# A change to a kernel

A Trainium2 kernel in raw Bass. Each change is traced through the code before it is run; then its result is given, and at the end why.

## The inputs

From the reference program:

~~~python
D_MODEL = 1024
BATCH = 1
SEQ = 1024
DEPTH = 1
CTX_LEN = 256
GRID_W = 64
D_MIX = D_MODEL
D_LRU = D_MIX // 2
LRU_BLOCKS = 8
LRU_BLOCK_W = D_LRU // LRU_BLOCKS
CONV_W = 4
LRU_C = 8.0
GLA_HEADS = 4
D_GLA_V = D_MIX - D_LRU
D_GLA_K = D_GLA_V // 2
GLA_DK = D_GLA_K // GLA_HEADS
GLA_DV = D_GLA_V // GLA_HEADS
GATE_RANK = 16
GATE_TAU = 16.0
GLA_CHUNK = 64
N_EXPERTS = 32
TOP_K = 4
D_EXPERT = D_MODEL
SWIGLU_LIMIT = 7.0
SWIGLU_ALPHA = 1.702
MOE_BLOCK = 128
N_MOD = 6
DEEPNORM_ALPHA = (2.0 * DEPTH) ** 0.25
DEEPNORM_BETA = (8.0 * DEPTH) ** -0.25
LN_EPS = 1e-5
RMS_EPS = 1e-6
SPLIT_SIZES = (D_LRU, D_LRU, D_GLA_K, D_GLA_K, D_GLA_V, D_GLA_V, GATE_RANK)
D_IN = sum(SPLIT_SIZES)
SPLIT_POINTS = tuple(sum(SPLIT_SIZES[:i + 1]) for i in range(len(SPLIT_SIZES) - 1))
kernel_name = "hymba_rglru_gla_moe_dit_layer"
f32 = jnp.float32
~~~

The reference program's inputs, by name, type and shape:

~~~text
x: float32 [1, 1024, 1024]
c: float32 [1, 1024]
ctx: float32 [1, 256, 1024]
c_ctx: float32 [1024]
w_ada: float32 [1, 1024, 6144]
b_ada: float32 [1, 6144]
w_in: float32 [1, 1024, 2576]
conv_w: float32 [1, 4, 512]
conv_b: float32 [1, 512]
lru_wa: float32 [1, 2, 8, 64, 64]
lru_ba: float32 [1, 2, 512]
lru_wx: float32 [1, 2, 8, 64, 64]
lru_bx: float32 [1, 2, 512]
lru_lam: float32 [1, 2, 512]
gla_wa: float32 [1, 2, 16, 256]
gla_ba: float32 [1, 2, 256]
gla_norm_g: float32 [1, 512]
w_out: float32 [1, 1024, 1024]
ln1_g: float32 [1, 1024]
ln1_b: float32 [1, 1024]
w_router: float32 [1, 1024, 32]
b_router: float32 [1, 32]
w_gate: float32 [1, 32, 1024, 1024]
b_gate: float32 [1, 32, 1024]
w_up: float32 [1, 32, 1024, 1024]
b_up: float32 [1, 32, 1024]
w_down: float32 [1, 32, 1024, 1024]
b_down: float32 [1, 32, 1024]
ln2_g: float32 [1, 1024]
ln2_b: float32 [1, 1024]
~~~

## The kernel

This version passes the check below. Parts that the changes do not touch are left out, as marked.

~~~python
import math
from contextlib import ExitStack
import concourse.bass as bass
from concourse import mybir
ALU = mybir.AluOpType
ACT = mybir.ActivationFunctionType
AX_X = mybir.AxisListType.X
F32 = mybir.dt.float32
I32 = mybir.dt.int32
U32 = mybir.dt.uint32
P = 128
BANK = 512
ds = bass.ds
class Chain:
    def __init__(self, eng, sem):
        self.eng, self.sem, self.n = eng, sem, 0
    def link(self, ins):
        self.n += 1
        ins.then_inc(self.sem, 1)
        self.eng.wait_ge(self.sem, self.n)
def layer(nc, x, c, ctx, c_ctx, w_ada, b_ada, w_in, conv_w, conv_b, lru_wa, lru_ba, lru_wx, lru_bx,
          lru_lam, gla_wa, gla_ba, gla_norm_g, w_out, ln1_g, ln1_b, w_router, b_router, w_gate,
          b_gate, w_up, b_up, w_down, b_down, ln2_g, ln2_b, out):
    SEQ, D = x.shape[1], x.shape[2]
# ... lines 25 to 28 left out
    KD = D // P
    NT, NTC = SEQ // P, CTX // P
    D_LRU = conv_w.shape[2]
    JL = D_LRU // P
# ... lines 33 to 38 left out
    NE, TOPK = w_router.shape[2], 4
# ... lines 40 to 42 left out
    HT, QR = 64, 32
    QW = D // 4
    MAXJ = NE - 1 + SEQ * TOPK // P
    OUTER, INNER = 16, 4
# ... lines 47 to 53 stand in the diff
    NOTOKEN = 1 << 20
    segs_all = [(0, 512), (512, 1024), (1024, L)]
    segs_lat = segs_all[:2]
    h2_dram = nc.dram_tensor("h2_rows", [SEQ, D], F32).ap()
    acc_dram = nc.dram_tensor("stream_rows", [SEQ, D], F32).ap()
    tab_dram = nc.dram_tensor("job_table", [P, NC], I32).ap()
    ctxs = ExitStack()
    with ctxs:
        def sb(name, shape, dt=F32):
            return ctxs.enter_context(nc.sbuf_tensor(name, shape, dt))
        def sem(name):
            return ctxs.enter_context(nc.semaphore(name))
        ident = sb("ident", [P, P])
# ... lines 67 to 71 left out
        adarow = sb("adarow", [P, 4, D])
# ... lines 73 to 76 left out
        tab = sb("tab", [1, NC * TROWS], I32)
        C_C, C_CTX, C_BADA, C_CONVW, C_CONVB = 0, 8, 16, 32, 48
        C_BA, C_BX, C_LAM, C_GBA, C_GN, NPAR = 52, 60, 68, 76, 80, 84
        AW = 45056
        arena = sb("arena", [P, AW])
        def reg(off, *shape):
            n = 1
            for s in shape:
                n *= s
            assert off + n <= AW
            v = arena[:, off:off + n]
            if len(shape) == 2:
                v = v.rearrange("p (a b) -> p a b", a=shape[0])
            if len(shape) == 3:
                v = v.rearrange("p (a b c) -> p a b c", a=shape[0], b=shape[1])
            if len(shape) == 4:
                v = v.rearrange("p (a b c d) -> p a b c d", a=shape[0], b=shape[1], c=shape[2])
            return v
# ... lines 95 to 198 left out
        ring = [reg(2048 * q, 2, D) for q in range(GUP + DNP)]
        o = O_X1 + 8192
        xg = reg(o, D); o += 1024
        xT = reg(o, KD, P); o += 1024
        gb = reg(o, D); o += 1024
        ub = reg(o, D); o += 1024
# ... lines 205 to 214 stand in the diff
        late = reg(0, 3, D)
        late_sum, late_neg, late_sq, late_std, late_r, late_id = (
            lw[:, c:c + 4] for c in (1816, 1820, 1824, 1828, 1832, 1836))
        late_id = late_id.bitcast(U32)
# ... lines 219 to 230 stand in the diff
        vch, ach, pch = sem("vector_chain"), sem("scalar_chain"), sem("pool_chain")
# ... lines 232 to 264 left out
        tab_col, moe_clear, mod_turned = sem("tab_col"), sem("moe_clear"), sem("mod_turned")
# ... lines 266 to 277 stand in the diff
        d_ln2, ln2_scaled, fin_ready, fin_stored = (
            sem("d_ln2"), sem("ln2_scaled"), sem("fin_ready"), sem("fin_stored"))
        row_mid, row_sq = sem("row_mid"), sem("row_sq")
        late_in, late_out = sem("late_in"), sem("late_out")
        JB = 5
# ... lines 283 to 292 left out
        for n, (kind, j, c0, w) in enumerate(tiles):
# ... lines 294 to 341 left out
        def half(ap):
# ... lines 343 to 348 left out
        def settle(eng):
            eng.sem_inc(settled, 1)
# ... lines 351 to 365 left out
        def _(sp):
            wada_v = w_ada[0].rearrange("(k p) n -> p k n", p=P)
            for j in range(4):
                sp.dma_start(wada1[j], wada_v[:, 2 * j:2 * j + 2, 0:4 * BANK]).then_inc(d_wada[j], 16)
# ... lines 370 to 399 left out
            sp.dma_start(ada_flat, b_ada[0:1, 2 * D:6 * D].partition_broadcast(P).rearrange("p a n -> p (a n)")).then_inc(d_bada, 16)
# ... lines 401 to 403 left out
            sp.dma_start(wv, win_v[:, :, CV:CV + BANK]).then_inc(d_wv, 16)
# ... lines 405 to 417 left out
            for i, v in enumerate((ln1_g, ln1_b)):
                sp.dma_start(ln1r[:, i], v.partition_broadcast(P).rearrange("p a n -> p (a n)")).then_inc(d_ln1, 16)
            sp.dma_start(wrt, w_router[0].rearrange("(k p) e -> p k e", p=P)).then_inc(d_rt, 16)
# ... lines 421 to 428 stand in the diff
                if t == NT:
                    sp.wait_ge(out_mm, 2 * NT)
                    gu_pieces(0, None)
# ... lines 432 to 445 left out
            sp.dma_start(tab[0:1, :], tab_dram[0:TROWS].rearrange("a b -> (a b)").unsqueeze(0)).then_inc(tab_ready, 16)
            sp.wait_ge(tab_ready, 32)
# ... lines 448 to 460 stand in the diff
            bias_rows(0)
            with sp.Fori(0, OUTER) as o4:
                live = sp.value_load(tab[0:1, ds(o4 * (INNER * NC) + J_LIVE, 1)], min_val=0, max_val=1)
                with sp.If(live > 0):
                    with sp.Fori(0, INNER) as i4:
                        u = o4 * INNER + i4
# ... lines 467 to 477 stand in the diff
                            with sp.If(u > 0):
                                spread = sp.value_load(tab[0:1, ds(u * NC + J_ORD, 1)], min_val=16, max_val=16 * NE)
                                sp.wait_ge(bdn_spread, spread)
                                settle(sp)
# ... lines 482 to 485 left out
            for t in range(NT):
                sp.wait_ge(fin_ready, t + 1)
# ... lines 488 to 529 stand in the diff
                for k in range(KD):
                    if k % 2 == 0 and sweep == sweeps[0]:
                        pe.wait_ge(d_dn[k // 2], order_)
                        if kind < 4:
                            settle(pe)
                    w = ring[GUP + k // 2][:, k % 2]
                    if sweep == "full":
                        for s in range(2):
                            mm = pe.matmul(ps[6 + s], aT[:, k, :], w[:, s * BANK:(s + 1) * BANK],
# ... lines 539 to 550 stand in the diff
                        mm.then_inc(dn_used, 1)
        def by_kind(eng, t, what):
            with eng.If(t > 2):
                with eng.If(t > 3):
                    what(4)
                with eng.Else():
                    what(3)
                eng.nop()
            with eng.Else():
                with eng.If(t == 2):
                    what(2)
                with eng.If(t == 1):
                    what(1)
                eng.nop()
        def job_row(eng, regs, row):
            eng.reg_load(regs, tab[0:1, ds(row * NC, len(regs))])
        def typ_of(eng, reg):
            return eng.snap(reg, min_val=0, max_val=4)
# ... lines 569 to 578 stand in the diff
            pe.wait_ge(d_par, 16 * 10)
            pe.transpose(ps[0][:, 0:NPAR], prow[0:NPAR, :], ident[0:NPAR, 0:NPAR]).then_inc(par_turned, 1)
# ... lines 581 to 760 left out
            def ranks(T):
                pe.wait_ge(sel_ready, T + 1)
                if T:
                    pe.matmul(ps[7][:, T * NE:(T + 1) * NE], ones[:, :], Mc[:, T - 1, :], start=True, stop=False,
                              skip_group_check=True)
                pe.matmul(ps[7][:, T * NE:(T + 1) * NE], tri[:, :], Mx[:, T, :], start=(T == 0), stop=True,
                          skip_group_check=True).then_inc(rank_mm, 1)
# ... lines 768 to 789 left out
            def first_rows(T):
                pe.wait_ge(list_in, T + 1)
                pe.matmul(ps[0][:, 0:TOPK], first_is[:, T, :], id1[:, T, :], start=(T == 0), stop=(T == NT - 1),
                          skip_group_check=True).then_inc(list_mm, 1)
# ... lines 794 to 831 left out
            pe.matmul(ps[7][:, NT * NE:(NT + 1) * NE], ones[:, :], Mc[:, NT - 1, :], start=True, stop=True,
                      skip_group_check=True).then_inc(rank_mm, 1)
# ... lines 834 to 836 left out
            pe.matmul(ps[0][:, TOPK:2 * TOPK], spread4, first4, start=True, stop=True,
                      skip_group_check=True).then_inc(list_mm, 1)
            def job_lists():
# ... lines 840 to 847 left out
                for t in range(4):
                    for p0, p1, _, _, _ in QUARTER:
                        mm = pe.matmul(ps[5][p0:p1, 2 * JOBS * t:2 * JOBS * (t + 1)], ident[:, QR * t:QR * (t + 1)],
                                       rows2[:, 0, :, :].rearrange("p j a -> p (j a)"), start=True, stop=True,
                                       skip_group_check=True)
                mm.then_inc(list_mm, 1)
                for p0, p1, _, _, _ in HALF:
                    mm = pe.matmul(ps[6][p0:p1, 0:2 * JOBS], ident[:, 0:HT],
# ... lines 856 to 884 stand in the diff
                                pe.reg_mov(to, of)
# ... lines 886 to 888 left out
        def _(act):
# ... lines 890 to 908 left out
            for j in (0, 2):
                act.copy(arow1[32 * j:32 * j + 2, :], ps[1][32 * j:32 * j + 2, :]).then_inc(arow1_ready, 1)
            act.wait_ge(ada1_ready, 1)
            for n in range(0, 24, 2):
# ... lines 913 to 915 left out
                act.activation(uT_out(n), uT_in(n), ACT.Identity,
                               bias=ada1[:, 0, k, who:who + 1], scale=ada1[:, 1, k, who:who + 1]).then_inc(uT_act, 1)
            def logit_size(pr, d):
# ... lines 919 to 924 left out
                for b, (s0, s1) in enumerate(segs_all):
                    act.wait_ge(z_min, n + b + 1)
                    act.activation(gBC[d][:, s0:s1], ps[JB + b][:, 0:s1 - s0], ACT.Abs, bias=gbias).then_inc(z_abs, 1)
            def log_term(pr, d):
# ... lines 929 to 932 left out
                act.activation(gBC[d], gBC[d], ACT.Ln, bias=1.0).then_inc(z_log, 1)
# ... lines 934 to 944 left out
            for what, i in plan:
# ... lines 946 to 959 left out
                if what in ("gate_r", "gate_i"):
# ... lines 961 to 967 left out
                    for b, (s0, s1) in enumerate(segs_all):
                        act.wait_ge(lru_mm, 3 * (2 * i + g) + b + 1)
                        act.activation((lB, lC)[g][:, s0:s1], ps[JB + b][:, 0:s1 - s0], ACT.Sigmoid,
                                       bias=par[:, (C_BA, C_BX)[g] + d * JL + j:(C_BA, C_BX)[g] + d * JL + j + 1]).then_inc(lru_sig, 1)
# ... lines 972 to 980 left out
                else:
                    kind, j, seg, n = jobs[i]
                    src = ps[i % JB]
                    if kind == "conv":
# ... lines 985 to 988 left out
                        act.activation(to, of, ACT.Identity,
                                       bias=par[:, C_CONVB + j:C_CONVB + j + 1],
                                       scale=par[:, C_CONVW + 2 * JL + j:C_CONVW + 2 * JL + j + 1]).then_inc(conv_started, 1)
                    elif by_act[i]:
# ... lines 993 to 1001 left out
                        else:
                            act.activation(grid_half(YT[:, JL + j], seg), half(src), ACT.Silu).then_inc(proj_act, 1)
# ... lines 1004 to 1023 left out
            def root(pr):
# ... lines 1025 to 1027 left out
                act.activation(ssq[:, :], ssq[:, :], ACT.Sqrt, scale=1.0 / DV, bias=eps_rms[:, :]).then_inc(rms_root, 1)
# ... lines 1029 to 1053 left out
            def std(n):
                act.wait_ge(var_ready, n + 1)
                act.activation(small[:, 48:49], small[:, 13:14], ACT.Sqrt, bias=eps_ln[:, :]).then_inc(std_ready, 1)
            act.wait_ge(mod_turned, 1)
            act.copy(mod2, ps[6][:, 2 * NE:2 * NE + 4 * KD].rearrange("p (s k a) -> p s k a", s=2, a=2)[:, :, :, 0]).then_inc(ada1_ready, 1)
            std(0)
            for T in range(NT):
# ... lines 1061 to 1066 left out
                for b in range(2 if T + 1 < NT else 1):
# ... lines 1068 to 1070 left out
                    for k in range(4 * b, 4 * b + 4):
                        mm = act.activation(h2T[:, k, :], ps[4 + b][:, (k % 4) * P:(k % 4 + 1) * P], ACT.Identity,
                                            bias=mod2[:, 0, k:k + 1], scale=mod2[:, 1, k:k + 1])
                    mm.then_inc(h2T_ready, 1)
                if T + 1 < NT:
# ... lines 1076 to 1082 stand in the diff
            job_row(act, [typ_c], 1)
# ... lines 1084 to 1086 left out
            def row_mean(T):
                act.wait_ge(row_mid, 2 * T + 1)
                act.activation(ln_neg[:, T:T + 1], ln_sum[:, T:T + 1], ACT.Copy, scale=-1.0 / D).then_inc(row_mid, 1)
            def row_squares(T):
                act.wait_ge(row_mid, 2 * T + 2)
                act.activation(sg, fin[:, T], ACT.Square, bias=ln_neg[:, T:T + 1], accum_out=ln_sq[:, T:T + 1]).then_inc(row_sq, 1)
            def row_std(T):
                act.wait_ge(row_sq, T + 1)
                act.activation(ln_std[:, T:T + 1], ln_sq[:, T:T + 1], ACT.Sqrt, scale=1.0 / D, bias=eps_ln[:, :]).then_inc(std_ready, 1)
            def late_stats(i):
# ... lines 1097 to 1099 left out
                act.activation(late_neg[:, i:i + 1], late_sum[:, i:i + 1], ACT.Copy, scale=-1.0 / D).then_inc(row_mid, 1)
                act.wait_ge(row_mid, n + 2)
                act.activation(sg, late[:, i], ACT.Square, bias=late_neg[:, i:i + 1], accum_out=late_sq[:, i:i + 1]).then_inc(row_sq, 1)
                act.wait_ge(row_sq, NT + i + 1)
                act.activation(late_std[:, i:i + 1], late_sq[:, i:i + 1], ACT.Sqrt, scale=1.0 / D, bias=eps_ln[:, :]).then_inc(std_ready, 1)
            def load_stream(u):
# ... lines 1106 to 1114 stand in the diff
                    act.dma_start(fin[:, t], acc_dram[t * P:(t + 1) * P, :]).then_inc(d_fin[t], 16)
            with act.Fori(0, OUTER) as o4:
                with act.If(typ_of(act, typ_p) + typ_of(act, typ_c) > 0):
                    with act.Fori(0, INNER) as i4:
                        u = o4 * INNER + i4
                        with act.If(typ_of(act, typ_p) + typ_of(act, typ_c) > 0):
# ... lines 1121 to 1130 stand in the diff
                                    late_stats(1)
                                    act.wait_ge(var_ready, NT + 1)
                                    act.activation(late_std[:, 2:3], mv[:, 1:2], ACT.Sqrt, bias=eps_ln[:, :]).then_inc(std_ready, 1)
                                act.nop()
                            with act.If(typ_of(act, typ_c) > 0):
                                act.wait_ge(g_biased, u + 1)
                                act.activation(sg, gb, ACT.Sigmoid, scale=SWIGLU).then_inc(sg_ready, 1)
                                with act.If(typ_of(act, typ_n) > 0):
                                    with act.If(typ_of(act, typ_m) < 1):
# ... lines 1140 to 1142 left out
                                        act.wait_ge(act_ready, u + 2)
# ... lines 1144 to 1157 left out
        def _(dve):
# ... lines 1159 to 1443 left out
            for t in range(NT):
# ... lines 1445 to 1462 left out
                for s in range(2):
                    q = slice(s * BANK, (s + 1) * BANK)
                    dve.wait_ge(out_mm, 2 * t + s + 1)
                    dve.tensor_tensor(yv[:, q], ps[2 * (t % 2) + s][:, :], adarow[:, 0, q], ALU.mult).then_inc(y_gated, 1)
# ... lines 1467 to 1481 left out
            mm.then_inc(h2T_ready, 1)
# ... lines 1483 to 1489 stand in the diff
                if kind in (1, 3):
                    mm = dve.tensor_copy(wcolq, row_w[:, 2 if kind == 1 else 3, ds(u, 1)])
                mm.then_inc(w_now, 1)
                dve.wait_ge(dn_used, u * DNP + DNP)
# ... lines 1494 to 1500 stand in the diff
                for p0, p1, c, b, n in parts:
                    mm = dve.scalar_tensor_tensor(out=yb[p0:p1, c:c + n], in0=yb[p0:p1, c:c + n],
                                                  scalar=(wcolq if c else wcol)[p0:p1],
                                                  in1=adarow[p0:p1, 3, b:b + n], op0=ALU.mult, op1=ALU.mult)
                mm.then_inc(y_dve, 1)
            def weigh_last(u, order_):
# ... lines 1507 to 1513 stand in the diff
            def normalise(T):
# ... lines 1515 to 1522 left out
            def finish(i, neg, op):
# ... lines 1524 to 1526 left out
                link(dve.reciprocal(late_r[:, i:i + 1], late_std[:, i:i + 1]))
# ... lines 1528 to 1546 stand in the diff
                dve.wait_ge(u_clipped, u + 1)
                dve.scalar_tensor_tensor(out=ub[:, w], in0=gb[:, w], scalar=LIMIT, in1=ub[:, w], op0=ALU.min,
                                         op1=ALU.mult).then_inc(ug_ready, 1)
                dve.wait_ge(sg_ready, u + 1)
# ... lines 1551 to 1556 stand in the diff
            r = lambda i: rt[:, i]
# ... lines 1558 to 1560 left out
            def cumulative(dst, src):
# ... lines 1562 to 1602 left out
            link(dve.tensor_tensor(tabc[:, J_FIRST:J_FIRST + 1], U[:, 11:12], U[:, 8:9], ALU.mult))
# ... lines 1604 to 1606 left out
            link(dve.tensor_scalar(tabc[:, J_STORED:J_STORED + 1], uf, 1.0, 16.0, ALU.max, ALU.mult))
# ... lines 1608 to 1614 stand in the diff
            dve.nop().then_inc(w_now, 1)
            dve.nop().then_inc(gu_free, 1)
            pad_of = r(PAD).unsqueeze(1).to_broadcast([P, NT, NE])
            ranks_ = ps[7][:, 0:NT * NE].rearrange("p (t e) -> p t e", t=NT)
            link(dve.tensor_scalar(r(PAD), r(PAD), float(QR), None, ALU.mult))
# ... lines 1620 to 1676 left out
            typ_p, ord_p, typ_c, ord_c, typ_n, ord_n, wait_p, wait_c = (
                dve.alloc_register(f"dve_{n}") for n in ("typ_p", "ord_p", "typ_c", "ord_c", "typ_n", "ord_n", "wait_p", "wait_c"))
# ... lines 1679 to 1685 left out
            with dve.Fori(0, OUTER) as o4:
                with dve.If(typ_of(dve, typ_p) + typ_of(dve, typ_c) > 0):
                    with dve.Fori(0, INNER) as i4:
                        u = o4 * INNER + i4
                        with dve.If(typ_of(dve, typ_p) + typ_of(dve, typ_c) > 0):
                            tp = typ_of(dve, typ_p)
                            job_row(dve, [typ_n, ord_n], u + 2)
# ... lines 1693 to 1700 stand in the diff
                                            normalise(T)
                                    dve.nop()
                                with dve.Else():
# ... lines 1704 to 1719 left out
                            with dve.If(typ_of(dve, typ_n) > 0):
                                dve.reg_alu(rows_n, typ_n, 16, ALU.mult)
                                dve.reg_alu(rows_in, rows_in, rows_n, ALU.add)
                                dve.reg_alu(wait_n, rows_in, 64, ALU.max)
# ... lines 1724 to 1730 stand in the diff
                            by_kind(dve, typ_of(dve, typ_c), lambda kind: swiglu(u, kind))
                            with dve.If(tp > 0):
# ... lines 1733 to 1738 stand in the diff
                                            ch.n = chained
                                            for T in range(NT // 2):
# ... lines 1741 to 1746 stand in the diff
                        dve.nop()
                    dve.nop()
        @block.gpsimd
        def _(pool):
# ... lines 1751 to 1777 left out
            for t in range(NT):
# ... lines 1779 to 1788 left out
                pool.tensor_tensor(chunked(h2b[:, t % 2]), chunked(h2b[:, t % 2]), natural(adarow[:, 1]), ALU.add).then_inc(h2_ready, 1)
# ... lines 1790 to 1792 left out
            def gather(col, n, kind):
                pool.tensor_copy(gidx.bitcast(I32).unsqueeze(2), tok_g[:, :, col]).then_inc(gidx_ready, 1)
# ... lines 1795 to 1802 left out
            def scatter(u, kind):
# ... lines 1804 to 1815 left out
                if kind == 4:
                    add_rows(sidx, slice(0, D), 1).then_inc(y_stored, 16)
                if kind == 3:
                    done = pool.value_load(tab[0:1, ds(u * NC + J_THREE, 1)], min_val=16, max_val=16 * NE)
                    add_rows(sidxq, slice(BANK, BANK + QW), 4).then_inc(yq_stored, 16)
                    pool.wait_ge(yq_stored, done)
                    settle(pool)
                if kind in (2, 3):
                    add_rows(sidx, slice(0, BANK), 2).then_inc(y_stored, 16)
                if kind == 1:
                    add_rows(sidxq, slice(BANK, BANK + QW), 4).then_inc(y_stored, 16)
# ... lines 1827 to 1829 left out
                                        bounds_check=SEQ - 1, oob_is_err=False).then_inc(late_in, 16)
# ... lines 1831 to 1838 stand in the diff
            pool.wait_ge(xT_ready, 1)
# ... lines 1840 to 1849 stand in the diff
            pool.nop().then_inc(dn_used, DNP)
            with pool.Fori(0, OUTER) as o4:
                live = pool.value_load(tab[0:1, ds(o4 * (INNER * NC) + J_LIVE, 1)], min_val=0, max_val=1)
                with pool.If(live > 0):
                    with pool.Fori(0, INNER) as i4:
                        u = o4 * INNER + i4
                        tc = pool.value_load(tab[0:1, ds(u * NC + (NC + J_TYP), 1)], min_val=0, max_val=4)
                        with pool.If(tc > 0):
# ... lines 1858 to 1863 left out
                            tp = pool.value_load(tab[0:1, ds(u * NC + J_TYP, 1)], min_val=0, max_val=4)
                            with pool.If(tp > 0):
                                with pool.If(u > 1):
                                    stored = pool.value_load(tab[0:1, ds(u * NC + J_STORED, 1)], min_val=16, max_val=16 * P)
# ... lines 1868 to 1881 stand in the diff
                                with pool.If(tc > 0):
                                    with pool.If(tn > 0):
                                        with pool.If(tm < 1):
# ... lines 1885 to 1887 left out
                                    with pool.Else():
# ... lines 1889 to 1895 stand in the diff
                                    pool.wait_ge(y_dve, u + 2)
                                    settle(pool)
                                    by_kind(pool, tp, lambda kind: scatter(u, kind))
                                pool.nop()
                            now = pool.value_load(tab[0:1, ds(u * NC + (NC + J_FIRST), 1)], min_val=0, max_val=1)
                            with pool.If(now > 0):
# ... lines 1902 to 1904 left out
                                pool.wait_ge(d_bdn, ordc)
# ... lines 1906 to 1942 left out
~~~

## The check

Each version is built for the chip and then run in the instruction-level simulator with its race detector on. The run must end, and the outputs must be finite and agree with the reference within bounds. A version can fail by a data race, a semaphore race, a deadlock, NaN or inf, wrong values, a read of memory that it has not written, or a refusal by the build. The simulator fills memory that was never written with NaN and refuses most reads of bytes that still belong to an earlier tile.

## Change 1, to the kernel above

~~~diff
--- before.py
+++ after.py
@@ -47,7 +47,7 @@
     assert OUTER * INNER >= MAXJ + 1
     JOBS = OUTER * INNER
     JW = JOBS + 4
-    GUP, DNP = 8, 4
+    GUP, NPAIR, DNP = 8, 4, 4
     NC = 8
     J_TYP, J_ORD, J_E, J_FIRST, J_LIVE, J_NJ, J_STORED, J_THREE = range(8)
     TROWS = OUTER * INNER + 4
@@ -205,10 +205,12 @@
         sg = reg(o, D); o += 1024
         aT = reg(o, KD, P); o += 1024
         yb = reg(o, D); o += 1024
-        ebias = reg(o, 3, D); o += 3072
+        ebq = reg(o, 2, QW); o += 512
+        ebd = reg(o, D); o += 1024
         assert o <= AW
         xacc = reg(16384, 2, D)
-        brow = adarow[0:1, 0:3, :].rearrange("p a b -> p (a b)")
+        wpair = [reg(4096 * m, 2, 2, D) for m in range(NPAIR)]
+        brow = adarow[0:1, 2, :]
         mod2 = ada1[:, :, :, :].rearrange("p a b c -> p (a b c)")[:, 0:2 * KD].rearrange("p (s k) -> p s k", s=2)
         fin = reg(O_X1, NT, D)
         ln2r = adarow[:, 0:2]
@@ -219,12 +221,12 @@
         tok_before = lw[:, 1024 + 8 * JOBS - 1:1024 + 8 * JOBS + JW - 1].bitcast(I32)
         psall = ctxs.enter_context(nc.psum_tensor("psall", [P, 8 * BANK], F32))
         ps = [psall[:, i * BANK:(i + 1) * BANK] for i in range(8)]
-        psG, psU = psall[:, 0:2 * BANK], psall[:, 2 * BANK:4 * BANK]
-        psT, psY = psall[:, 4 * BANK:6 * BANK], psall[:, 6 * BANK:8 * BANK]
+        psGU = psall[:, 0:4 * BANK].rearrange("p (t g n) -> p t g n", t=4, g=2)
+        psY = psall[:, 6 * BANK:8 * BANK]
         FULL = [(0, P, 0, 0, D)]
         HALF = [(HT * j, HT * j + HT, 0, BANK * j, BANK) for j in range(2)]
         QUARTER = [(QR * j, QR * j + QR, BANK, QW * j, QW) for j in range(4)]
-        JOB_KINDS = {4: (FULL, 0, D), 3: (HALF + QUARTER, 0, BANK + QW), 2: (HALF, 0, BANK), 1: (QUARTER, BANK, BANK + QW)}
+        DOWN_PARTS = {4: FULL, 3: HALF + QUARTER, 2: HALF, 1: QUARTER}
         QUARTER_AT = {1: 0, 3: HT}
         settled = sem("settled")
         var_ready, std_ready = sem("var_ready"), sem("std_ready")
@@ -266,12 +268,12 @@
         y_biased, w_now = sem("y_biased"), sem("w_now")
         d_gu = [sem(f"d_gu{q}") for q in range(GUP)]
         d_dn = [sem(f"d_dn{q}") for q in range(DNP)]
-        d_bias, d_bdn, bias_spread, bdn_spread = sem("d_bias"), sem("d_bdn"), sem("bias_spread"), sem("bdn_spread")
+        d_bias, d_bdn, bdn_spread = [sem("d_bias_gate"), sem("d_bias_up")], sem("d_bdn"), sem("bdn_spread")
         gu_used, dn_used, gu_free = sem("gu_used"), sem("dn_used"), sem("gu_free")
         xg_ready, xT_ready = sem("xg_ready"), sem("xT_ready")
         g_biased, sg_ready, u_clipped, ug_ready, act_ready = (
             sem("g_biased"), sem("sg_ready"), sem("u_clipped"), sem("ug_ready"), sem("act_ready"))
-        act_turned, aT_act, aT_dve = sem("act_turned"), sem("aT_act"), sem("aT_dve")
+        aT_ready = sem("aT_ready")
         y_dve, y_stored, yq_stored, yb_free = sem("y_dve"), sem("y_stored"), sem("yq_stored"), sem("yb_free")
         gidx_ready, sidx_ready = sem("gidx_ready"), sem("sidx_ready")
         d_fin = [sem(f"d_fin{t}") for t in range(NT)]
@@ -421,8 +423,8 @@
             sp.dma_start(brt, b_router.partition_broadcast(P).rearrange("p a n -> p (a n)")).then_inc(d_rt, 16)
             def gu_pieces(e, u):
                 for q in range(GUP):
-                    if u is not None:
-                        sp.wait_ge(gu_used, GUP * u + (q + 1))
+                    if u is not None and q % 2 == 0:
+                        sp.wait_ge(gu_used, NPAIR * u + (q // 2 + 1))
                     w_v = (w_gate, w_up)[q % 2][0].rearrange("e (q c p) n -> e q p c n", c=2, p=P)[:, q // 2]
                     sp.dma_start(ring[q], w_v[ds(e, 1)].rearrange("a p c n -> p (a c) n")).then_inc(d_gu[q], 16)
             for t in range(NT + 1):
@@ -448,13 +450,14 @@
             def dn_pieces(e, u):
                 for q in range(DNP):
                     sp.wait_ge(dn_used, DNP * u + (q + 1))
-                    w_v = w_down[0].rearrange("e (q c p) n -> e q p c n", c=2, p=P)[:, q]
+                    w_v = w_down[0].rearrange("e (p q c) n -> e q p c n", q=DNP, c=2)[:, q]
                     sp.dma_start(ring[GUP + q], w_v[ds(e, 1)].rearrange("a p c n -> p (a c) n")).then_inc(d_dn[q], 16)
             def bias_rows(e):
                 for g, b_v in enumerate((b_gate, b_up)):
-                    sp.dma_start(brow[:, g * D:(g + 1) * D], b_v[0][ds(e, 1)]).then_inc(d_bias, 16)
+                    rows = b_v[0][ds(e, 1)].rearrange("a (j n) -> (a j) n", j=4)
+                    sp.dma_start(ebq[:, g], rows.unsqueeze(1).to_broadcast([4, QR, QW])).then_inc(d_bias[g], 16)
             def down_row(e):
-                sp.dma_start(brow[:, 2 * D:3 * D], b_down[0][ds(e, 1)]).then_inc(d_bdn, 16)
+                sp.dma_start(brow, b_down[0][ds(e, 1)]).then_inc(d_bdn, 16)
             for b in range(2):
                 sp.wait_ge(x_stored[b], 8 * NT)
             sp.wait_ge(moe_clear, 1)
@@ -467,11 +470,9 @@
                         nxt = sp.value_load(tab[0:1, ds(u * NC + (2 * NC + J_FIRST), 1)], min_val=0, max_val=1)
                         with sp.If(nxt > 0):
                             e = sp.value_load(tab[0:1, ds(u * NC + (2 * NC + J_E), 1)], min_val=0, max_val=NE - 1)
-                            spread = sp.value_load(tab[0:1, ds(u * NC + (NC + J_ORD), 1)], min_val=16, max_val=16 * NE)
-                            sp.wait_ge(bias_spread, spread)
-                            settle(sp)
+                            gu_pieces(e, u)
+                            sp.wait_ge(gu_free, u + 2)
                             bias_rows(e)
-                            gu_pieces(e, u)
                         now = sp.value_load(tab[0:1, ds(u * NC + (NC + J_FIRST), 1)], min_val=0, max_val=1)
                         with sp.If(now > 0):
                             ed = sp.value_load(tab[0:1, ds(u * NC + (NC + J_E), 1)], min_val=0, max_val=NE - 1)
@@ -488,42 +489,23 @@
                 sp.dma_start(out[0, t * P:(t + 1) * P, :], fin[:, t]).then_inc(fin_stored, 16)
             sp.wait_ge(fin_stored, 16 * NT)
             sp.wait_ge(late_out, 48)
-        def gate_up(pe, kind, u, order_, k0, k1, first=False):
-            if k0 == 0:
+        def gate_up(pe, groups, u, order_, m0, m1):
+            if m0 == 0:
                 pe.wait_ge(xT_ready, u + 1)
-            sweeps = {4: ("full",), 3: ("half", "quarter"), 2: ("half",), 1: ("quarter",)}[kind]
-            for sweep in sweeps:
-                for q in range(k0, k1):
-                    g = q % 2
-                    if q < 2 and sweep == sweeps[0]:
-                        if g == 0 and not first:
-                            pe.wait_ge(g_biased, u)
-                        if g == 1:
-                            pe.wait_ge(gu_free, u + 1)
-                    if sweep == sweeps[0]:
-                        pe.wait_ge(d_gu[q], order_)
-                        if kind < 4:
-                            settle(pe)
-                    for k in (2 * (q // 2), 2 * (q // 2) + 1):
-                        w = ring[q][:, k % 2]
-                        if sweep == "full":
-                            for s in range(2):
-                                mm = pe.matmul(ps[2 * g + s], xT[:, k, :], w[:, s * BANK:(s + 1) * BANK],
-                                               start=(k == 0), stop=(k == KD - 1))
-                        if sweep == "half":
-                            for j in range(2):
-                                mm = pe.matmul(ps[2 * g][HT * j:HT * j + HT, :], xT[:, k, 0:HT], w[:, j * BANK:(j + 1) * BANK],
-                                               start=(k == 0), stop=(k == KD - 1), skip_group_check=True)
-                        if sweep == "quarter":
-                            r = slice(QUARTER_AT[kind], QUARTER_AT[kind] + QR)
-                            for j in range(4):
-                                mm = pe.matmul(ps[2 * g + 1][QR * j:QR * j + QR, 0:QW], xT[:, k, r], w[:, j * QW:(j + 1) * QW],
-                                               start=(k == 0), stop=(k == KD - 1), skip_group_check=True)
-                    if sweep == sweeps[-1]:
-                        mm.then_inc(gu_used, 1)
+                pe.wait_ge(gu_free, u + 1)
+            for m in range(m0, m1):
+                for q in (2 * m, 2 * m + 1):
+                    pe.wait_ge(d_gu[q], order_)
+                    settle(pe)
+                for k in (2 * m, 2 * m + 1):
+                    for t in range(groups):
+                        for j in range(4):
+                            mm = pe.matmul(psGU[QR * j:QR * j + QR, t], xT[:, k, QR * t:QR * t + QR],
+                                           wpair[m][:, :, k % 2, QW * j:QW * j + QW],
+                                           start=(k == 0), stop=(k == KD - 1), skip_group_check=True)
+                mm.then_inc(gu_used, 1)
         def down(pe, kind, u, order_):
-            pe.wait_ge(aT_act, u + 1)
-            pe.wait_ge(aT_dve, u + 1)
+            pe.wait_ge(aT_ready, u + 1)
             pe.wait_ge(y_biased, u + 1)
             sweeps = {4: ("full",), 3: ("half", "quarter"), 2: ("half",), 1: ("quarter",)}[kind]
             for sweep in sweeps:
@@ -539,12 +521,13 @@
                                            start=(k == 0), stop=(k == KD - 1))
                     if sweep == "half":
                         for j in range(2):
-                            mm = pe.matmul(ps[6][HT * j:HT * j + HT, :], aT[:, k % 4, HT * (k // 4):HT * (k // 4) + HT],
+                            mm = pe.matmul(ps[6][HT * j:HT * j + HT, :], aT[:, k, 0:HT],
                                            w[:, j * BANK:(j + 1) * BANK],
                                            start=(k == 0), stop=(k == KD - 1), skip_group_check=True)
                     if sweep == "quarter":
+                        r = slice(QUARTER_AT[kind], QUARTER_AT[kind] + QR)
                         for j in range(4):
-                            mm = pe.matmul(ps[7][QR * j:QR * j + QR, 0:QW], aT[:, 4 + k % 2, QR * (k // 2):QR * (k // 2) + QR],
+                            mm = pe.matmul(ps[7][QR * j:QR * j + QR, 0:QW], aT[:, k, r],
                                            w[:, j * QW:(j + 1) * QW],
                                            start=(k == 0), stop=(k == KD - 1), skip_group_check=True)
                     if k % 2 and sweep == sweeps[-1]:
@@ -569,10 +552,6 @@
         def ord_of(eng, reg, bounded):
             eng.reg_alu(bounded, reg, 16, ALU.max)
             return eng.snap(bounded, min_val=16, max_val=16 * NE)
-        def turn(pe, src, n, first=0):
-            for k in range(first, n):
-                mm = pe.transpose(psT[:, k * P:(k + 1) * P], src[:, k * P:(k + 1) * P], ident[:, :])
-            return mm
         @block.tensor
         def _(pe):
             pe.wait_ge(const_ready, 1)
@@ -856,29 +835,23 @@
                                    rows2[:, 0, :, :].rearrange("p j a -> p (j a)"), start=True, stop=True,
                                    skip_group_check=True)
                 mm.then_inc(list_mm, 1)
-            pe.nop().then_inc(act_turned, 1)
             pe.wait_ge(tab_ready, 32)
             typ_p, ord_p, typ_c, ord_c, typ_n, ord_n, wait_p, wait_c = (
                 pe.alloc_register(f"pe_{n}") for n in ("typ_p", "ord_p", "typ_c", "ord_c", "typ_n", "ord_n", "wait_p", "wait_c"))
             job_row(pe, [typ_p, ord_p], 1)
             job_row(pe, [typ_c, ord_c], 2)
             t0, o0 = typ_of(pe, typ_p), ord_of(pe, ord_p, wait_p)
-            by_kind(pe, t0, lambda kind: gate_up(pe, kind, 0, o0, 0, GUP // 2, True))
+            by_kind(pe, t0, lambda kind: gate_up(pe, kind, 0, o0, 0, NPAIR // 2))
             job_lists()
-            by_kind(pe, t0, lambda kind: gate_up(pe, kind, 0, o0, GUP // 2, GUP))
+            by_kind(pe, t0, lambda kind: gate_up(pe, kind, 0, o0, NPAIR // 2, NPAIR))
             with pe.Fori(0, OUTER) as o4:
                 with pe.If(typ_of(pe, typ_p) + typ_of(pe, typ_c) > 0):
                     with pe.Fori(0, INNER) as i4:
                         u = o4 * INNER + i4 + 1
                         with pe.If(typ_of(pe, typ_p) + typ_of(pe, typ_c) > 0):
                             t, on_ = typ_of(pe, typ_c), ord_of(pe, ord_c, wait_c)
-                            by_kind(pe, t, lambda kind: gate_up(pe, kind, u, on_, 0, GUP // 2))
+                            by_kind(pe, t, lambda kind: gate_up(pe, kind, u, on_, 0, NPAIR))
                             tp, op_ = typ_of(pe, typ_p), ord_of(pe, ord_p, wait_p)
-                            with pe.If(tp > 0):
-                                pe.wait_ge(act_ready, u + 1)
-                                by_kind(pe, tp, lambda kind: turn(pe, ub, JOB_KINDS[kind][2] // P, JOB_KINDS[kind][1] // P).then_inc(act_turned, 1))
-                                pe.nop()
-                            by_kind(pe, t, lambda kind: gate_up(pe, kind, u, on_, GUP // 2, GUP))
                             job_row(pe, [typ_n, ord_n], u + 2)
                             by_kind(pe, tp, lambda kind: down(pe, kind, u, op_))
                             for to, of in ((typ_p, typ_c), (ord_p, ord_c), (typ_c, typ_n), (ord_c, ord_n)):
@@ -1076,7 +1049,6 @@
                     std(T + 1)
             act.wait_ge(top_exp_in, 1)
             act.activation(ev, ev, ACT.Exp).then_inc(top_exp, 1)
-            act.nop().then_inc(aT_act, 1)
             act.wait_ge(tab_ready, 32)
             typ_p, typ_c, typ_n, typ_m = (act.alloc_register(f"act_{n}") for n in ("typ_p", "typ_c", "typ_n", "typ_m"))
             act.reg_mov(typ_p, 0)
@@ -1106,9 +1078,6 @@
                 stored = act.value_load(tab[0:1, ds(u * NC + J_STORED, 1)], min_val=16, max_val=16 * P)
                 act.wait_ge(y_stored, stored)
                 settle(act)
-                spread = act.value_load(tab[0:1, ds(u * NC + (2 * NC + J_ORD), 1)], min_val=16, max_val=16 * NE)
-                act.wait_ge(bias_spread, spread)
-                settle(act)
                 for i, v in enumerate((ln2_g, ln2_b)):
                     act.dma_start(ln2r[:, i], v.partition_broadcast(P).rearrange("p a n -> p (a n)")).then_inc(d_ln2, 16)
                 for t in range(NT):
@@ -1121,10 +1090,7 @@
                             job_row(act, [typ_n], u + 2)
                             job_row(act, [typ_m], u + 3)
                             with act.If(typ_of(act, typ_p) > 0):
-                                act.wait_ge(act_turned, u + 1)
-                                act.copy(aT[:, 0:4].rearrange("p k n -> p (k n)"), ps[4]).then_inc(aT_act, 1)
                                 with act.If(typ_of(act, typ_c) < 1):
-                                    act.copy(aT[:, 4:8].rearrange("p k n -> p (k n)"), ps[5]).then_inc(aT_dve, 1)
                                     act.wait_ge(late_in, 16)
                                     late_stats(0)
                                     act.wait_ge(late_in, 48)
@@ -1483,7 +1449,7 @@
             select(NT - 1)
             dve.tensor_tensor(ev, mx8[:, :, 0:TOPK], mx8[:, :, 0:1].to_broadcast([P, NT, TOPK]), ALU.subtract).then_inc(top_exp_in, 1)
             def weigh(u, kind, order_):
-                parts, lo, hi = JOB_KINDS[kind]
+                parts = DOWN_PARTS[kind]
                 dve.wait_ge(y_dve, u + 1)
                 if kind > 1:
                     mm = dve.tensor_copy(wcol, row_w[:, 0 if kind == 4 else 1, ds(u, 1)])
@@ -1494,7 +1460,7 @@
                 dve.wait_ge(bdn_spread, order_)
                 dve.wait_ge(yb_free, u + 1)
                 for p0, p1, c, b, n in parts:
-                    mm = dve.tensor_tensor(yb[p0:p1, c:c + n], psY[p0:p1, c:c + n], ebias[p0:p1, 2, b:b + n], ALU.add)
+                    mm = dve.tensor_tensor(yb[p0:p1, c:c + n], psY[p0:p1, c:c + n], ebd[p0:p1, b:b + n], ALU.add)
                 mm.then_inc(y_biased, 1)
                 dve.wait_ge(w_now, u + 1)
                 dve.wait_ge(y_biased, u + 2)
@@ -1507,7 +1473,7 @@
                 link(dve.tensor_copy(wcol, row_w[:, 0, ds(u, 1)]))
                 dve.wait_ge(dn_used, u * DNP + DNP)
                 dve.wait_ge(bdn_spread, order_)
-                link(dve.tensor_tensor(gb, psY, ebias[:, 2], ALU.add))
+                link(dve.tensor_tensor(gb, psY, ebd, ALU.add))
                 link(dve.scalar_tensor_tensor(out=gb, in0=gb, scalar=wcol, in1=adarow[:, 3], op0=ALU.mult, op1=ALU.mult))
             def turn_rows_in():
                 dve.transpose(xT.rearrange("p b (t s) -> p t b s", t=4), xg.rearrange("p (t b i) -> p t b i", t=4, b=KD)).then_inc(xT_ready, 1)
@@ -1528,19 +1494,18 @@
                 dve.wait_ge(ln2_scaled, NT + i + 1)
                 dve.scalar_tensor_tensor(out=late[:, i], in0=late[:, i], scalar=late_r[:, i:i + 1], in1=ln2r[:, 1],
                                          op0=ALU.mult, op1=ALU.add).then_inc(fin_ready, 1)
-            def swiglu(u, kind):
-                parts, lo, hi = JOB_KINDS[kind]
+            def swiglu(u, groups):
                 s7 = 1.0 / (1.0 + math.exp(-SWIGLU * LIMIT))
-                dve.wait_ge(gu_used, u * GUP + GUP)
-                dve.wait_ge(bias_spread, order_)
-                for p0, p1, c, b, n in parts:
-                    mm = dve.tensor_tensor(gb[p0:p1, c:c + n], psG[p0:p1, c:c + n], ebias[p0:p1, 0, b:b + n], ALU.add)
-                mm.then_inc(g_biased, 1)
-                for p0, p1, c, b, n in parts:
-                    mm = dve.scalar_tensor_tensor(out=ub[p0:p1, c:c + n], in0=psU[p0:p1, c:c + n], scalar=1.0,
-                                                  in1=ebias[p0:p1, 1, b:b + n], op0=ALU.add, op1=ALU.add)
-                mm.then_inc(gu_free, 1)
-                w = slice(lo, hi)
+                w = slice(0, QW * groups)
+                gv, uv = (v[:, w].rearrange("p (t n) -> p t n", t=groups) for v in (gb, ub))
+                bias = [ebq[:, g].unsqueeze(1).to_broadcast([P, groups, QW]) for g in range(2)]
+                dve.wait_ge(gu_used, u * NPAIR + NPAIR)
+                dve.wait_ge(d_bias[0], order_)
+                dve.tensor_tensor(gv, psGU[:, 0:groups, 0], bias[0], ALU.add).then_inc(g_biased, 1)
+                dve.wait_ge(d_bias[1], order_)
+                dve.wait_ge(aT_ready, u + 1)
+                dve.scalar_tensor_tensor(out=uv, in0=psGU[:, 0:groups, 1], scalar=1.0, in1=bias[1],
+                                         op0=ALU.add, op1=ALU.add).then_inc(gu_free, 1)
                 dve.wait_ge(gu_free, u + 2)
                 dve.tensor_scalar(ub[:, w], ub[:, w], 1.0 - LIMIT, 1.0 + LIMIT, ALU.max, ALU.min).then_inc(u_clipped, 1)
                 dve.wait_ge(g_biased, u + 1)
@@ -1551,6 +1516,11 @@
                 dve.wait_ge(ug_ready, u + 1)
                 dve.scalar_tensor_tensor(out=ub[:, w], in0=sg[:, w], scalar=s7, in1=ub[:, w], op0=ALU.min,
                                          op1=ALU.mult).then_inc(act_ready, 1)
+            def turn_activations(u, groups):
+                dve.wait_ge(act_ready, u + 2)
+                dve.wait_ge(dn_used, u * DNP + DNP)
+                dve.transpose(aT[:, :, 0:QR * groups].rearrange("p b (t s) -> p t b s", s=QR),
+                              ub[:, 0:QW * groups].rearrange("p (t i b) -> p t b i", i=QR, b=KD)).then_inc(aT_ready, 1)
             first_ranks(NT - 1, NT + 1)
             first_slots(NT - 1)
             CNT, NQ, NJ, IJ, JS, NN, IO, ON, T0, T1, PAD, N3, I3 = range(13)
@@ -1608,7 +1578,7 @@
             dve.nop().then_inc(tab_col, 1)
             dve.wait_ge(xg_ready, 64)
             turn_rows_in()
-            dve.nop().then_inc(aT_dve, 1)
+            dve.nop().then_inc(aT_ready, 1)
             dve.nop().then_inc(act_ready, 1)
             dve.nop().then_inc(y_dve, 2)
             dve.nop().then_inc(y_biased, 2)
@@ -1693,8 +1663,6 @@
                             job_row(dve, [typ_m], u + 3)
                             with dve.If(tp > 0):
                                 with dve.If(typ_of(dve, typ_c) > 0):
-                                    dve.wait_ge(act_turned, u + 1)
-                                    dve.tensor_copy(aT[:, 4:8].rearrange("p k n -> p (k n)"), ps[5]).then_inc(aT_dve, 1)
                                     with dve.If(typ_of(dve, typ_n) < 1):
                                         ch.n = chained + 4
                                         for T in range(4, 6):
@@ -1724,7 +1692,7 @@
                                 rows_due = dve.snap(wait_n, min_val=64, max_val=64 * JOBS)
                                 dve.wait_ge(xg_ready, rows_due)
                                 settle(dve)
-                                dve.wait_ge(gu_used, u * GUP + GUP)
+                                dve.wait_ge(gu_used, u * NPAIR + NPAIR)
                                 settle(dve)
                                 turn_rows_in()
                             order_ = ord_of(dve, ord_c, wait_c)
@@ -1733,6 +1701,7 @@
                                 orderp = ord_of(dve, ord_p, wait_p)
                                 with dve.If(typ_of(dve, typ_c) > 0):
                                     by_kind(dve, tp, lambda kind: weigh(u, kind, orderp))
+                                    by_kind(dve, typ_of(dve, typ_c), lambda groups: turn_activations(u, groups))
                                     with dve.If(typ_of(dve, typ_n) > 0):
                                         with dve.If(typ_of(dve, typ_m) < 1):
                                             dve.wait_ge(d_ln2, 32)
@@ -1741,6 +1710,9 @@
                                                 normalise(T)
                                         dve.nop()
                                     dve.nop()
+                                dve.nop()
+                            with dve.Else():
+                                by_kind(dve, typ_of(dve, typ_c), lambda groups: turn_activations(u, groups))
                                 dve.nop()
                             for to, of in ((typ_p, typ_c), (ord_p, ord_c), (typ_c, typ_n), (ord_c, ord_n)):
                                 dve.reg_mov(to, of)
@@ -1831,8 +1803,6 @@
             pool.wait_ge(moe_clear, 1)
             rows_in(4)
             pool.nop().then_inc(gidx_ready, 1)
-            pool.wait_ge(d_bias, 32)
-            pool.partition_broadcast(ebias[:, 0:2].rearrange("p a n -> p (a n)"), brow[:, 0:2 * D]).then_inc(bias_spread, 16)
             pool.nop().then_inc(yb_free, 1)
             pool.nop().then_inc(sidx_ready, 1)
             pool.wait_ge(tab_ready, 32)
@@ -1840,10 +1810,8 @@
             pool.wait_ge(moe_clear, 2)
             t2 = pool.value_load(tab[0:1, 2 * NC + J_TYP:2 * NC + J_TYP + 1], min_val=0, max_val=4)
             by_kind(pool, t2, lambda kind: gather(slice(2, 3), 2, kind))
-            def spread_rows():
-                pool.partition_broadcast(ebias[:, 0:2].rearrange("p a n -> p (a n)"), brow[:, 0:2 * D]).then_inc(bias_spread, 16)
             def spread_down():
-                pool.partition_broadcast(ebias[:, 2], brow[:, 2 * D:3 * D]).then_inc(bdn_spread, 16)
+                pool.partition_broadcast(ebd, brow).then_inc(bdn_spread, 16)
             pool.wait_ge(moe_clear, 3)
             for b in range(2):
                 pool.wait_ge(x_stored[b], 8 * NT)
@@ -1868,14 +1836,6 @@
                                     pool.wait_ge(y_stored, stored)
                                     settle(pool)
                                 pool.nop().then_inc(yb_free, 1)
-                            nxt = pool.value_load(tab[0:1, ds(u * NC + (2 * NC + J_FIRST), 1)], min_val=0, max_val=1)
-                            with pool.If(nxt > 0):
-                                ordn = pool.value_load(tab[0:1, ds(u * NC + (2 * NC + J_ORD), 1)], min_val=16, max_val=16 * NE)
-                                pool.wait_ge(gu_free, u + 2)
-                                settle(pool)
-                                pool.wait_ge(d_bias, ordn * 2)
-                                settle(pool)
-                                spread_rows()
                             with pool.If(tp > 0):
                                 tn = pool.value_load(tab[0:1, ds(u * NC + (2 * NC + J_TYP), 1)], min_val=0, max_val=4)
                                 tm = pool.value_load(tab[0:1, ds(u * NC + (3 * NC + J_TYP), 1)], min_val=0, max_val=4)
@@ -1889,7 +1849,7 @@
                                         pool.tensor_copy(late_id[:, 0:3].bitcast(I32), tok_before[:, ds(u, 3)]).then_inc(gidx_ready, 1)
                                         pool.wait_ge(gidx_ready, u + 2)
                                         settle(pool)
-                                        pool.wait_ge(gu_used, u * GUP + GUP)
+                                        pool.wait_ge(gu_used, u * NPAIR + NPAIR)
                                         settle(pool)
                                         late_rows(0)
                                         pool.wait_ge(late_in, 16)
~~~

### Trace

1. Hunks in order.
   - Constants: `NPAIR = 4`.
   - Arena: `ebias` (3072 words) becomes `ebq` (512) and `ebd` (1024). `wpair[m]` views `ring[2m]` and `ring[2m+1]`. `brow` is now `adarow[0:1, 2, :]` only.
   - PSUM: `psGU` views banks 0–3, `psT` goes, and `DOWN_PARTS` replaces `JOB_KINDS`.
   - Semaphores: `d_bias` is a list of two. `bias_spread`, `act_turned`, `aT_act` and `aT_dve` go, and `aT_ready` comes.
   - SP: `gu_pieces` waits per pair, `w_down` rows are regrouped, `bias_rows` writes `ebq` directly, and the loop waits on `gu_free`.
   - PE: `gate_up` is rewritten, `down` reads `aT` differently, and `turn` is removed.
   - ACT: the `aT` copies and the `bias_spread` wait in `load_stream` go.
   - DVE: `weigh` and `weigh_last` read `ebd`, `swiglu` is rewritten, and `turn_activations` is added in two branches.
   - Pool: the gate/up broadcast goes, and a `gu_used` count changes.

2. Views. `ring[q]` starts at 2048q and is [2, D]. `wpair[m] = reg(4096 * m, 2, 2, D)` indexes (g, c, n): g=0 is ring[2m] (gate) and g=1 is ring[2m+1] (up), matching `(w_gate, w_up)[q % 2]`. The moving operand `wpair[m][:, :, k % 2, QW*j:QW*j+QW]` is [128, 2, 256], which is 512 columns. `psGU[.., t]` is [32, 2, 256], exactly bank t, 2048 bytes. The Trainium skill's PSUM page limits one matmul to one bank, and this fits. The arena sum shrinks by 1536 words.

3. Do the accumulation groups clear each other? The order is m, k, t, j, with `start=(k == 0)`. Each (t, j) pair is its own bank × 32-partition quadrant, and the PSUM page gives the clear as the bank × the quadrants written. M=32 at partitions 0, 32, 64 and 96 stays in one quadrant. With 4 groups there are 16 starts at k=0 in 16 distinct regions, then k=1..7 accumulate. No clear meets another group. The split after m=1 leaves the groups open over `job_lists`, whose printed outputs are `ps[5]` and `ps[6]`; lines 840 to 847 are left out.

4. Token and feature map. For token 32t+s and column 256j+n, the product lands at partition 32j+s, bank t, column 256g+n. `ebq[:, g]` should therefore hold bias 256j+n on partitions 32j..32j+31. The source [4, 256], broadcast to [4, 32, 256], enumerates (j, s, n) and fills that. Kinds 4, 3, 2 and 1 mean 128, 96, 64 and 32 tokens, equal to 32·groups.

   `turn_activations`: ub[32j+s, 256t+8i+b] goes to aT[32j+i, b, 32t+s]. The feature is 256j+8i+b = 8(32j+i)+b = 8p+b. `w_down` as "e (p q c) n" places row 8p+2q+c at k=2q+c, which is 8p+k. The two agree. In `down`, half reads tokens 0:64, and quarter reads 0:32 for kind 1 or 64:96 for kind 3. These agree with the tokens that HALF and QUARTER receive in `weigh`.

5. Is the bias DMA legal? Its destination is [128, 256] and its source [4, 32, 256], with equal element counts and equal order. A DMA source may repeat elements, by the Trainium skill's DMA page. That page takes k as dividing both slowest dims, so 4 engines serve it and the semaphore still reaches 16. Whether the builder demands equal shapes is not shown by the printed lines. This stays open as a build risk only.

6. `gu_used`. PE adds 4 per job. At SP trip u, loading for job u+1, the wait is 4u+m+1, so trip 0 waits 1, 2, 3, 4 and trip 5 waits 21..24. Odd q skips the wait, but q=2m already waited on the pair. The increment sits on the pair's last matmul, and matmuls complete in program order (TensorE page). DVE and Pool wait `u * NPAIR + NPAIR`, which is 4 at u=0. Consistent.

7. `gu_free` now guards both halves of banks 0–3. It starts at 1 from `dve.nop()`, and `swiglu(u)` takes it to u+2. PE waits u+1, hence for swiglu(u-1). Could the gate read, signalled by `g_biased`, still be running when `gu_free` rises? Both are VectorE instructions on a strict FIFO, and the later one carries `gu_free`. The gate read streams before the up read starts, as the VectorE pipeline-flush description requires. The `g_biased` wait is thus redundant.

8. `ebq` refill. SP waits `gu_free, u + 2` before `bias_rows`, so both bias reads of job u are done. `swiglu` waits `d_bias[0]` and `d_bias[1]` at the expert's order (16, 32, ...). Each semaphore has one DMA in flight, because the next issue follows a `gu_free` that followed both waits. The first fill follows SP's `x_stored` and `moe_clear` waits; earlier arena tenants lie in lines left out.

9. `aT_ready`. The nop makes 1. DVE trip 0: `swiglu(0)` waits 1. The Else branch (tp = 0) runs `turn_activations(0, ...)` with `act_ready` ≥ 2 (nop plus job 0) and `dn_used` ≥ 4 (Pool's `pool.nop().then_inc(dn_used, DNP)`), and gives 2. PE at u=1 runs gate_up(1), then down for job 0 waiting `aT_ready` ≥ 2. DVE trip 1: `swiglu(1)` waits 2 before overwriting `ub`, `weigh` waits `dn_used` 8 from that down, and the turn waits 8 too, so `aT` is free. For the last job J-1, trip J-1 gives J+1, and PE at u=J waits J+1. The counts close.

10. Does SP's new wait make a cycle? SP trip u waits for swiglu(u) before `dn_pieces` of job u. swiglu(u) needs gate_up(u), whose weights came at SP trip u-1, and turn(u-1), which needs down(u-2), whose pieces came at SP trip u-2. Neither needs down weights of job u. gate_up(u) needs `xT_ready` u+1 from DVE trip u-1, before swiglu(u-1) there. In DVE trip u, `weigh` needs down(u-1), which follows gate_up(u), loaded at trip u-1. The chain goes back in u, so no cycle appears.

11. DVE operands. `psGU[:, 0:groups, 0]` is the only PSUM input, and the other is a step-0 SBUF broadcast, both starting at partition 0. The transpose input steps (256, 1, 8) and the output (32, 128, 1) over three free dims. Both are fp32 in SBUF, with 32×32 blocks. No printed rule is broken.

12. Removed waits. ACT no longer waits `act_turned`, which implied the previous `act_ready`. The next `sg` write waits `g_biased, u + 1`, which DVE raises after turn(u-1) waited `act_ready` u+1. That closes the main path. `late_stats(0)` also writes `sg`; its predecessor in the last-job branch is among lines 1144 to 1157, left out, so it remains a small race risk. `load_stream` drops `bias_spread`: `brow` no longer touches `adarow[:, 0:2]`, so the ln2 load meets no bias row.

13. ACT still reads the whole of `gb` for small kinds, but only `sg[:, w]` is used, with w = 0:256·groups, all written by `gv`. Stale `aT` columns beyond 32·groups are not read, since only kind 4 uses `aT[:, k, :]`.

14. Weighing. No certain fault is found. The open points are the shape form of the bias DMA and the late `sg` scratch. The riskiest new access is the single `aT` write by DVE, closed by `dve.wait_ge(dn_used, u * DNP + DNP)` and by `pe.wait_ge(aT_ready, u + 1)`. The forecast is a pass.

Verdict before the run: it passes the check (chance of passing: 76 in 100).

### Result

The version failed with a data race.

~~~text
RaceCondition: Single-core race (core 0)
WRITE(arena) without proper synchronization with prior op READ(arena) which is DVE instruction #1403, but this WRITE is only synchronized with DVE instructions through #1399.
Prior Instruction I-5993 : DVE TensorScalarPtr wait:S[ug_ready]>=R[DVE_tmp_5982] out=[dt.float32@arena_set+35840:[[45056, 128], [1, 1024]]] in=[dt.float32@arena_set+36864:[[45056, 128], [1, 1024]], 0.9999933040433311, dt.float32@arena_set+35840:[[45056, 128], [1, 1024]]] op0=AluOpType.min reverse0=False op1=AluOpType.mult reverse1=False apply_transpose=False is_tensor_scalar_addr=False is_scalar_tensor_tensor=True is_tensor_tensor_scan=False negate_second_output=False  update:S[act_ready]++1
Current Instruction I-4032 : ACT Activation wait:S[row_mid]>=18 out=[dt.float32@arena_set+36864:[[45056, 128], [1, 1024]], dt.float32@lruw_set+1824:[[2048, 128], [1, 1]]] in=[dt.float32@arena_set:[[45056, 128], [1, 1024]], dt.float32@lruw_set+1820:[[2048, 128], [1, 1]], 1, 0] func=ActivationFunctionType.Square  update:S[row_sq]++1
~~~

## Trying a fix

Step 12 of the trace named this as a risk. ACT I-4032 is the `Square` of `late_stats(0)`, writing `sg`. DVE #1403, updating `act_ready`, still reads `sg`. Removing `act_turned` removed the cover, so `act_ready` at `u + 1` must be awaited in that branch.

~~~diff
--- before.py
+++ after.py
@@ -1092,4 +1092,6 @@
                             with act.If(typ_of(act, typ_p) > 0):
                                 with act.If(typ_of(act, typ_c) < 1):
+                                    act.wait_ge(act_ready, u + 1)
+                                    settle(act)
                                     act.wait_ge(late_in, 16)
                                     late_stats(0)
~~~

With J jobs the branch runs at u = J. The `dve.nop()` and J calls of `swiglu` bring `act_ready` to J + 1, so the wait covers the last `sg` read and cannot starve. That job's ACT sigmoid is already issued, so no cycle appears. `settle(act)` only raises a count with no printed waiter. A later race or wrong values hidden so far remain the main risk, since left-out lines use the same scratch. Chance of passing: 84 in 100.

The patched version passed the check.

The run confirms that `act_ready` at `u + 1` closes the race; the patched version was not run on a chip. The wait cures the fault and keeps the whole change. It orders the `late_in` wait and the whole of `late_stats(0)` after the last `swiglu`, although only the `Square` that writes `sg` needed that order. The pass does not show that `settle(act)` is needed.

## Why change 1 failed

Before the change, PE raised `act_turned` only after its own wait for `act_ready`, so ACT inherited the end of that job's `swiglu`. The Trainium skill's architecture page gives the rule: engines run independently unless a semaphore orders them. A chip could therefore overwrite `sg` during the last job's read and corrupt its activations; no run on a chip shows whether it does.

The trace in hindsight. Step 12 found the pair but left it as "a small race risk", because the predecessor in the last-job branch was said to lie in left-out lines. The branch is printed: `act.If(typ_of(act, typ_c) < 1)`, with `late_in` and `late_stats(0)`. The predecessor is the previous trip's `swiglu`, printed too. Walking the final trip without the deleted wait shows no printed wait that covers that read. The other branch prints `act.wait_ge(act_ready, u + 2)`, a hint that such scratch use needs this order. Step 14 then weighed the point as open and forecast a pass. It also ranked the `aT` write as the riskiest new access, while the access that raced was the write of `sg`.

Step 7 also rests on a weak reason. The VectorE page says that a next op that is not held starts earlier than the full flush, so calling the flush required goes too far. The patched version keeps that `gu_free` arrangement and passes.

To carry over. When a handshake between engines is deleted, list what each removed wait ordered through its chain, including scratch buffers, and, for each order that is still needed, find what now gives it on every branch, the last trip's tail included.
